# A change to a kernel

A Trainium2 kernel in Tile. Each change is traced through the code before it is run; then its result is given, and at the end why.

## The inputs

From the reference program:

~~~python
D_MODEL = 1024
BATCH = 1
SEQ = 1024
DEPTH = 1
HEAD_DIM = 64
RET_HEADS = 8
ATTN_HEADS = 8
ATTN_KV_HEADS = 2
ATTN_GROUP = ATTN_HEADS // ATTN_KV_HEADS
RET_WIDTH = RET_HEADS * HEAD_DIM
ATTN_WIDTH = ATTN_HEADS * HEAD_DIM
KV_WIDTH = ATTN_KV_HEADS * HEAD_DIM
MIX_WIDTH = RET_WIDTH + ATTN_WIDTH
IN_PROJ_WIDTH = 4 * RET_WIDTH + ATTN_WIDTH + 2 * KV_WIDTH
CHUNK = 128
WINDOW = 128
BLOCK = 128
PLE_DIM = 256
FFN_HIDDEN = ((8 * D_MODEL + 767) // 768) * 256
ALPHA = (2.0 * DEPTH) ** 0.25
BETA = (8.0 * DEPTH) ** -0.25
LN_EPS = 1e-5
GN_EPS = 1e-5
NEG_INF = -1e30
kernel_name = "hybrid_retention_swa_deepnorm_encoder"
_drawn_inputs = setup_inputs
def setup_inputs(seed: int = 0) -> dict:
    key = jax.random.key(seed)
    ks = jax.random.split(key, 18)
    nrm = lambda k, shape, scale: jax.random.normal(k, shape, jnp.float32) * scale
    base_log2 = -5.0 - jnp.arange(RET_HEADS, dtype=jnp.float32)
    return {
        "x": nrm(ks[0], (BATCH, SEQ, D_MODEL), 1.0),
        "p": nrm(ks[1], (DEPTH, BATCH, SEQ, PLE_DIM), 1.0),
        "w_in": nrm(ks[2], (DEPTH, D_MODEL, IN_PROJ_WIDTH), D_MODEL ** -0.5),
        "ret_decay_fwd": base_log2[None] + nrm(ks[3], (DEPTH, RET_HEADS), 0.1),
        "ret_decay_bwd": base_log2[None] + nrm(ks[4], (DEPTH, RET_HEADS), 0.1),
        "ret_gn_gain": 1.0 + nrm(ks[5], (DEPTH, RET_WIDTH), 0.02),
        "attn_sink": nrm(ks[6], (DEPTH, ATTN_HEADS), 0.5),
        "w_out": nrm(ks[7], (DEPTH, MIX_WIDTH, D_MODEL), BETA * MIX_WIDTH ** -0.5),
        "ln1_gain": 1.0 + nrm(ks[8], (DEPTH, D_MODEL), 0.02),
        "ln1_bias": nrm(ks[9], (DEPTH, D_MODEL), 0.02),
        "w_ffn_gate": nrm(ks[10], (DEPTH, D_MODEL, FFN_HIDDEN), D_MODEL ** -0.5),
        "w_ffn_up": nrm(ks[11], (DEPTH, D_MODEL, FFN_HIDDEN), D_MODEL ** -0.5),
        "w_ffn_down": nrm(ks[12], (DEPTH, FFN_HIDDEN, D_MODEL), BETA * FFN_HIDDEN ** -0.5),
        "w_ple_proj": nrm(ks[13], (DEPTH, PLE_DIM, D_MODEL), BETA * PLE_DIM ** -0.5),
        "w_ple_gate": nrm(ks[14], (DEPTH, D_MODEL, D_MODEL), D_MODEL ** -0.5),
        "ln2_gain": 1.0 + nrm(ks[15], (DEPTH, D_MODEL), 0.02),
        "ln2_bias": nrm(ks[16], (DEPTH, D_MODEL), 0.02),
    }
def setup_inputs(seed=0):
    import zlib
    import numpy as np
    out = dict(_drawn_inputs(seed))
    spreads = {}
    factors = {'ret_gn_gain': 8.0,
     'attn_sink': 8.0,
     'ln1_gain': 2.96,
     'ln1_bias': 2.809,
     'ln2_gain': 2.864,
     'ln2_bias': 2.858}
    for name, (base, spread) in spreads.items():
        noise = np.random.default_rng([zlib.crc32(name.encode()), seed]).standard_normal(out[name].shape)
        drawn = base * np.exp(spread * noise) if base else spread * noise
        out[name] = __import__('jax').numpy.asarray(drawn.astype(out[name].dtype))
    for name, factor in factors.items():
        out[name] = (out[name] * factor).astype(out[name].dtype)
    return out
~~~

## The kernel

This version passes the check below.

~~~python
import concourse.bass as bass
import concourse.tile as tile
from concourse import mybir
F32 = mybir.dt.float32
F32R = mybir.dt.float32r
AF = mybir.ActivationFunctionType
ALU = mybir.AluOpType
AX = mybir.AxisListType
PSUM = bass.MemoryType.PSUM
P = 128
S = 1024
D = 1024
KT = D // P
NT = S // P
HF = 512
NPAIR = 4
HID = 2816
NHID = HID // P
ALPHA = 2.0 ** 0.25
EPS = 1e-5
NKT = 3 * P
C_ID, C_DP, C_DN, C_MF, C_MB, C_BD = 0, 128, 256, 384, 512, 640
C_QF, C_QB, C_BASE = 768, 896, 1024
C_KF, C_KB, C_MH, C_TWO = 1408, 1409, 1410, 1411
C_W = 1412
def layer(tc, xT, xn, w_first, w_mt, w_rv, w_out, w_pg, w_pe, pT, w_gu, w_dn,
          consts, dec_b, dec_c, sink, gng, lnp, out):
    nc = tc.nc
    act, dve, pool, pe, sp = nc.scalar, nc.vector, nc.gpsimd, nc.tensor, nc.sync
    import contextlib
    es = contextlib.ExitStack()
    ent = es.enter_context
    cp = ent(tc.tile_pool(name="cp", bufs=1))
    big = ent(tc.tile_pool(name="big", bufs=1))
    wp = ent(tc.tile_pool(name="wp", bufs=4))
    ps = ent(tc.tile_pool(name="ps", bufs=2, space=PSUM))
    uid = [0]
    def nm(s):
        uid[0] += 1
        return f"{s}{uid[0]}"
    def bank(tag, shape=(P, HF)):
        return ps.tile(list(shape), F32, tag=tag, bufs=NB[tag], name=nm("b" + tag))
    NB = {"mm": 2, "s": 2, "t": 2, "o": 2}
    ring = [t for k in range(4) for t in NB if k < NB[t]]
    rot = [0]
    def anybank(shape=(P, HF)):
        rot[0] += 1
        return bank(ring[rot[0] % 8], shape)
    def split(raw, hi, lo):
        act.activation(hi, raw, AF.Copy)
        dve.tensor_tensor(lo, raw, hi.bitcast(F32), ALU.subtract)
    def mm3(o, lh, ll, rh, rl, start, stop):
        pe.matmul(o, lh, rh, start=start, stop=False)
        pe.matmul(o, lh, rl, start=False, stop=False)
        pe.matmul(o, ll, rh, start=False, stop=stop)
    last = {}
    def cmm(key, *args, **kw):
        ins = pe.matmul(*args, **kw)
        if key in last:
            tc.add_manual_dep(ins.ins, last[key], mybir.DependencyInfo(
                mybir.DependencyClass.NoSync, mybir.DependencyReason.DATA), reason="accumulation order")
        last[key] = ins.ins.name
    def rawt(w):
        return wp.tile([P, w], F32, tag="raw", bufs=2, name=nm("raw"))
    def unit(src, pl=None, tag="w", cut=1):
        r = rawt(HF)
        sp.dma_start(r, src)
        t = (pl or wp).tile([P, 2, HF], F32R, tag=tag, bufs=4, name=nm("w"))
        split(r, t[:, 0, :], t[:, 1, :])
        return t
    def unit2(src, pl=None, tag="w"):
        r = rawt(2 * HF)
        sp.dma_start(r, src)
        ts = []
        for i in range(2):
            t = (pl or wp).tile([P, 2, HF], F32R, tag=tag, bufs=4, name=nm("w"))
            split(r[:, i * HF:(i + 1) * HF], t[:, 0, :], t[:, 1, :])
            ts.append(t)
        return ts
    def big8(tag):
        return big.tile([P, 2, S], F32R, tag=tag, bufs=4, name=nm("H"))
    bp = es.enter_context(contextlib.ExitStack())
    bpool = bp.enter_context(tc.tile_pool(name="bp", bufs=1))
    def bt(shape, tag, bufs=None, dt=F32):
        return bpool.tile(list(shape), dt, tag=tag, bufs=bufs, name=nm(tag))
    xr4 = bt([P, 4, S], "rv")
    xraw = [xr4[:, k, :] for k in range(4)] + [bt([P, S], t) for t in ("kdec", "pt", "qq", "av")]
    xs = []
    st = {}
    for (m, h), t in zip([(m, h) for m in range(4) for h in range(2)], [t for t in ("mm", "t", "s", "o") for _ in range(NB[t])]):
        st[m, h] = bank(t)
    wf = []
    for kt in range(KT):
        r = xraw[kt]
        xt = big8(f"H{kt // 4}")
        if kt == 0:
            w0 = rawt(2 * HF)
            sp.dma_start(w0[:, :HF], w_first[0][:, :HF])
            for h in range(2):
                sl = slice(h * HF, (h + 1) * HF)
                sp.dma_start(r[:, sl], xT[kt][:, sl])
            sp.dma_start(w0[:, HF:], w_first[0][:, HF:])
            wf = []
            for j in range(2):
                wt_ = wp.tile([P, 2, HF], F32R, tag="w", bufs=4, name=nm("w"))
                wr = w0[:, j * HF:(j + 1) * HF]
                dve.tensor_copy(wt_[:, 0, :], wr)
                dve.tensor_tensor(wt_[:, 1, :], wr, wt_[:, 0, :].bitcast(F32), ALU.subtract)
                wf.append(wt_)
        else:
            if kt % 2 == 0:
                wf = unit2(w_first[kt // 2])
            sp.dma_start(r, xT[kt])
        w = wf[kt % 2]
        for h in range(2):
            sl = slice(h * HF, (h + 1) * HF)
            split(r[:, sl], xt[:, 0, sl], xt[:, 1, sl])
        xs.append(xt)
        for m, h in ([(m, h) for m in range(4) for h in range(2)] if kt else [(m, h) for h in range(2) for m in range(4)]):
            sl = slice(h * HF, (h + 1) * HF)
            mm3(st[m, h], w[:, 0, m * P:(m + 1) * P], w[:, 1, m * P:(m + 1) * P],
                xt[:, 0, sl], xt[:, 1, sl], kt == 0, kt == KT - 1)
    cst = cp.tile([P, C_W], F32, name="cst")
    sp.dma_start(cst, consts)
    ident = cst[:, C_ID:C_ID + P]
    skb = cp.tile([P, 8], F32, name="skb")
    sp.dma_start(skb, sink.partition_broadcast(P))
    gn = cp.tile([P, 4], F32, name="gn")
    sp.dma_start(gn, gng)
    rr = cp.tile([P, 24], F32, name="rr")
    sp.dma_start(rr[:, 0:16], dec_b.partition_broadcast(P))
    for h in range(2):
        sp.dma_start(rr[64 * h:64 * h + 64, 16:24], dec_c[h].partition_broadcast(64))
    lt = cp.tile([P, 4, 24], F32, name="lt")
    t_, u_, d_, m_ = (lt[:, i, :] for i in range(4))
    pool.tensor_tensor(t_, cst[:, C_TWO:C_TWO + 1].to_broadcast([P, 24]), rr, ALU.pow)
    dve.tensor_scalar(u_, t_, -1.0, 1.0, ALU.mult, ALU.add)
    act.activation(rr, u_, AF.Ln)
    dve.tensor_scalar(d_, u_, 1.0, None, ALU.subtract)
    dve.tensor_scalar(m_, d_, 0.0, None, ALU.is_equal)
    dve.tensor_tensor(d_, d_, m_, ALU.subtract)
    dve.tensor_tensor(rr, rr, m_, ALU.subtract)
    dve.reciprocal(m_, d_)
    dve.tensor_tensor(rr, rr, m_, ALU.mult)
    lg = cp.tile([P, 24], F32, name="lg")
    dve.scalar_tensor_tensor(lg, rr, -1.0, t_, ALU.mult, ALU.mult)
    kd = cp.tile([P, 2, 8], F32, name="kd")
    act.activation(kd[:, 0, :], lg[:, 0:8], AF.Exp, scale=cst[:, C_KF:C_KF + 1])
    act.activation(kd[:, 1, :], lg[:, 8:16], AF.Exp, scale=cst[:, C_KB:C_KB + 1])
    cd = cp.tile([P, 8], F32, name="cd")
    act.activation(cd, lg[:, 16:24], AF.Exp, scale=float(P))
    def slope(i, g):
        return 2.0 ** -(i + 4 * g + 1)
    def ev_rk(b, rk, h):
        act.activation(rk[:, h * HF:(h + 1) * HF], b, AF.Copy, scale=0.125)
    def ev_rq(b, rq, h):
        dve.tensor_copy(rq[:, h * HF:(h + 1) * HF], b)
    def ev_aq(b, qs, h, i):
        sl = slice(h * HF, (h + 1) * HF)
        for g in range(2):
            sc_ = 0.125 / slope(i, g)
            a = slice(64 * g, 64 * g + 64)
            z = slice(64 * (1 - g), 64 * (1 - g) + 64)
            act.activation(qs[g][a, sl], b[a], AF.Copy, scale=sc_)
            dve.scalar_tensor_tensor(qs[g][z, sl], b[a], sc_, qs[g][a, sl].bitcast(F32), ALU.mult, ALU.subtract)
    def new_pair():
        return (bt([P, S], "rkq", 3), bt([P, S], "rkq", 3),
                [bt([P, S], "aq", 3, F32R) for _ in range(2)])
    pairs = [new_pair()]
    k1 = [bt([P, S], f"k1{g}", dt=F32R) for g in range(2)]
    klo = bt([P, S], "klo", dt=F32R)
    for h in range(2):
        ev_rk(st[0, h], pairs[0][0], h)
        ev_rq(st[1, h], pairs[0][1], h)
    for h in range(2):
        sl = slice(h * HF, (h + 1) * HF)
        b = st[2, h]
        for g in range(2):
            a = slice(64 * g, 64 * g + 64)
            z = slice(64 * (1 - g), 64 * (1 - g) + 64)
            act.activation(k1[g][a, sl], b[a], AF.Copy)
            dve.tensor_tensor(klo[a, sl], b[a], k1[g][a, sl].bitcast(F32), ALU.subtract)
            act.activation(k1[g][z, sl], b[a], AF.Copy)
    for h in range(2):
        ev_aq(st[3, h], pairs[0][2], h, 0)
    def mtile(idx, evac):
        w = unit2(w_mt[idx])
        for h in range(2):
            sl = slice(h * HF, (h + 1) * HF)
            b = bank("mm")
            for kt in range(KT):
                c = slice((kt % 4) * P, (kt % 4 + 1) * P)
                wk = w[kt // 4]
                mm3(b, wk[:, 0, c], wk[:, 1, c], xs[kt][:, 0, sl], xs[kt][:, 1, sl], kt == 0, kt == KT - 1)
            evac(b, h)
    av = bt([P, NT, P], "av")
    def ev_av(b, h):
        tmp = bt([P, HF], "ym", 2)
        dve.tensor_copy(tmp, b)
        tb = bank("t", (P, 4, P))
        for j in range(4):
            pe.transpose(tb[:, j, :], tmp[:, j * P:(j + 1) * P], ident)
        act.activation(av[:, 4 * h:4 * h + 4, :], tb, AF.Copy)
    rv = bt([P, NT, HF], "rv")
    def proj_rv():
        wr = []
        for kt in range(KT):
            r = rawt(HF)
            sp.dma_start(r, w_rv[kt])
            t = big.tile([P, 2, HF], F32R, tag="A", bufs=8, name=nm("A")) if kt < 6 else \
                bt([P, 2, HF], ("pt", "qq")[kt - 6], dt=F32R)
            split(r, t[:, 0, :], t[:, 1, :])
            wr.append(t)
        for t in range(NT):
            b = bank("mm")
            c = slice(t * P, (t + 1) * P)
            for kt in range(KT):
                mm3(b, xs[kt][:, 0, c], xs[kt][:, 1, c], wr[kt][:, 0, :], wr[kt][:, 1, :], kt == 0, kt == KT - 1)
            if t % 2:
                dve.tensor_copy(rv[:, t, :], b)
            else:
                act.activation(rv[:, t, :], b, AF.Copy)
    def retention_tables(i):
        qd = bt([P, 2, P], "qd")
        for d, c in ((0, C_QF), (1, C_QB)):
            act.activation(qd[:, d, :], cst[:, c:c + P], AF.Exp, scale=lg[:, 16 + 4 * d + i:17 + 4 * d + i])
        dt = bt([P, 2, P], "dt")
        for h in range(2):
            e = bt([P, 2, P], "sc", 3)
            act.activation(e[:, 0, :], cst[:, C_DP:C_DP + P], AF.Exp, scale=lg[:, 2 * i + h:2 * i + h + 1])
            act.activation(e[:, 1, :], cst[:, C_DN:C_DN + P], AF.Exp, scale=lg[:, 8 + 2 * i + h:9 + 2 * i + h])
            pool.tensor_tensor(e, e, cst[:, C_MF:C_MF + 2 * P].rearrange("p (a b) -> p a b", a=2), ALU.mult)
            pool.tensor_tensor(dt[:, h, :], e[:, 0, :], e[:, 1, :], ALU.add)
        return qd, dt
    def retention(i, y):
        rk, rq, _ = pairs[i]
        qd, dt = retention_tables(i)
        A = [bt([P, NT - 1, P], f"kv{d}") for d in range(2)]
        for hh in range(2):
            tb = bank("t", (P, 4, P))
            for j in range(4):
                n = 4 * hh + j
                pe.transpose(tb[:, j, :], rk[:, n * P:(n + 1) * P], ident)
            kdec = bt([P, 2, 4, P], "kdec")
            for d in range(2):
                dve.tensor_tensor(
                    kdec[:, d].rearrange("p n (h e) -> p n h e", h=2),
                    tb.rearrange("p n (h e) -> p n h e", h=2),
                    kd[:, d, 2 * i:2 * i + 2].unsqueeze(1).unsqueeze(3).to_broadcast([P, 4, 2, 64]),
                    ALU.mult)
            for d in range(2):
                b = bank("t", (P, 4, P))
                js = [j for j in range(4) if 4 * hh + j != (7, 0)[d]]
                for j in js:
                    n = 4 * hh + j
                    pe.matmul(b[:, j, :], kdec[:, d, j, :], rv[:, n, i * P:(i + 1) * P], start=True, stop=True)
                j0, j1 = js[0], js[-1] + 1
                dve.tensor_tensor(A[d][:, 4 * hh + j0 - d:4 * hh + j1 - d, :], b[:, j0:j1, :],
                                  cst[:, C_BD:C_BD + P].unsqueeze(1).to_broadcast([P, j1 - j0, P]), ALU.mult)
        for n in range(1, 7):
            dve.scalar_tensor_tensor(A[0][:, n, :], A[0][:, n - 1, :], cd[:, i:i + 1], A[0][:, n, :], ALU.mult, ALU.add)
            k = 6 - n
            dve.scalar_tensor_tensor(A[1][:, k, :], A[1][:, k + 1, :], cd[:, 4 + i:5 + i], A[1][:, k, :], ALU.mult, ALU.add)
        yms = []
        for hh in range(2):
            sl = slice(hh * HF, (hh + 1) * HF)
            pt = bt([P, 2, 4, P], "pt")
            for h in range(2):
                b = bank("s", (P, 4, P))
                for j in range(4):
                    c = slice((4 * hh + j) * P, (4 * hh + j + 1) * P)
                    pe.matmul(b[:, j, :], rk[64 * h:64 * h + 64, c], rq[64 * h:64 * h + 64, c], start=True, stop=True)
                dve.tensor_tensor(pt[:, h], b, dt[:, h, :].unsqueeze(1).to_broadcast([P, 4, P]), ALU.mult)
            qq = bt([P, 2, 4, P], "qq")
            for d in range(2):
                dve.tensor_tensor(qq[:, d], rq[:, sl].rearrange("p (n c) -> p n c", n=4),
                                  qd[:, d, :].unsqueeze(1).to_broadcast([P, 4, P]), ALU.mult)
            o = bank("o", (P, 4, P))
            for j in range(4):
                n = 4 * hh + j
                cr = [(qq[:, d, j, :], A[d][:, (n - 1, n)[d], :]) for d in range(2) if n != (0, 7)[d]]
                def inner(h, start, stop):
                    e = slice(64 * h, 64 * h + 64)
                    cmm(("r", i, hh), o[:, j, e], pt[:, h, j, :], rv[:, n, i * P + 64 * h:i * P + 64 * h + 64],
                              start=start, stop=stop)
                if len(cr) == 2:
                    cmm(("r", i, hh), o[:, j, :], *cr[0], start=True, stop=False)
                    inner(0, False, False)
                    inner(1, False, False)
                    cmm(("r", i, hh), o[:, j, :], *cr[1], start=False, stop=True)
                else:
                    for h in range(2):
                        e = slice(64 * h, 64 * h + 64)
                        cmm(("r", i, hh), o[:, j, e], cr[0][0], cr[0][1][:, e], start=True, stop=False)
                        inner(h, False, True)
            og = o.rearrange("p n (h e) -> p (n h) e", h=2)
            sm = bt([P, 3, 8], "sm", 2)
            dve.tensor_reduce(sm[:, 0, :], og, AX.X, ALU.add, negate=True)
            ym = bt([P, 8, 64], "ym", 2)
            dve.scalar_tensor_tensor(ym, sm[:, 0, :].unsqueeze(2).to_broadcast([P, 8, 64]), 1.0 / 64, og, ALU.mult, ALU.add)
            sq = bt([P, 8, 64], "sq", 2)
            act.activation(sq, ym, AF.Square)
            dve.tensor_reduce(sm[:, 1, :], sq, AX.X, ALU.add)
            dve.tensor_scalar(sm[:, 1, :], sm[:, 1, :], 1.0 / 64, EPS, ALU.mult, ALU.add)
            pool.tensor_tensor(sm[:, 2, :], sm[:, 1, :], cst[:, C_MH:C_MH + 1].to_broadcast([P, 8]), ALU.pow)
            dve.tensor_tensor(ym, ym, sm[:, 2, :].unsqueeze(2).to_broadcast([P, 8, 64]), ALU.mult)
            yms.append(ym.rearrange("p (n h) e -> p n (h e)", h=2))
        def tail():
            for hh in range(2):
                tb = bank("t", (P, 4, P))
                for j in range(4):
                    pe.transpose(tb[:, j, :], yms[hh][:, j, :], ident)
                act.activation(y[:, hh * HF:(hh + 1) * HF].rearrange("p (n c) -> p n c", n=4), tb, AF.Copy,
                               scale=gn[:, i:i + 1])
        return tail
    def attention(i, y):
        qs = pairs[i][2]
        sts, os = {}, {}
        def block(n):
            hh, j = divmod(n, 4)
            if j == 0:
                sts[hh] = bt([P, 4, 4, 2], "st", 2)
            st_ = sts[hh]
            lo, hi = max(n - 1, 0), min(n + 2, NT)
            nk = (hi - lo) * P
            tc0 = C_BASE + (lo - n + 1) * P
            qc = slice(n * P, (n + 1) * P)
            sc = [bt([P, NKT + 4], "sc", 3) for _ in range(2)]
            for g in range(2):
                pool.tensor_copy(sc[g][:, nk:nk + 1], skb[:, 2 * i + g:2 * i + g + 1])
            for g in range(2):
                a = slice(64 * g, 64 * g + 64)
                b = bank("s")
                pe.matmul(b[:, :nk], qs[g][:, qc], k1[g][:, lo * P:hi * P], start=True, stop=False)
                pe.matmul(b[:, :nk], qs[g][a, qc], klo[a, lo * P:hi * P], start=False, stop=True)
                dve.tensor_tensor_reduce(sc[g][:, :nk], cst[:, tc0:tc0 + nk], b[:, :nk], slope(i, g),
                                         skb[:, 2 * i + g:2 * i + g + 1], ALU.add, ALU.max, st_[:, 0, j, g:g + 1])
            dve.tensor_scalar(st_[:, 1, j, :], st_[:, 0, j, :], -1.0, None, ALU.mult)
            for g in range(2):
                act.activation(sc[g][:, :nk + 1], sc[g][:, :nk + 1], AF.Exp, bias=st_[:, 1, j, g:g + 1],
                               accum_out=st_[:, 2, j, g:g + 1])
            pts = []
            for g in range(2):
                tb = bank("t", (P, 4, P))
                for kb in range(hi - lo):
                    pe.transpose(tb[:, kb, :], sc[g][:, kb * P:(kb + 1) * P], ident)
                p_ = bt([P, 3, P], "ptr", 4)
                act.activation(p_[:, :hi - lo, :], tb[:, :hi - lo, :], AF.Copy)
                pts.append(p_)
            return lo, hi, pts
        def pv(n, lo, hi, pts):
            hh, j = divmod(n, 4)
            if j == 0:
                os[hh] = bank("o", (P, 4, P))
            for kb in range(hi - lo):
                for g in range(2):
                    cmm(("a", i, hh), os[hh][64 * g:64 * g + 64, j, :], av[:, lo + kb, 64 * g:64 * g + 64],
                        pts[g][:, kb, :], start=kb == 0, stop=kb == hi - lo - 1)
        def finish(hh):
            yv = y[:, hh * HF:(hh + 1) * HF].rearrange("p (n c) -> p n c", n=4)
            act.activation(yv, os[hh], AF.Copy)
            st_ = sts[hh]
            dve.reciprocal(st_[:, 3], st_[:, 2])
            rb = bt([P, 4, 2, 64], "sq", 2)
            pool.tensor_copy(rb, st_[:, 3].unsqueeze(3).to_broadcast([P, 4, 2, 64]))
            tb = bank("t", (P, 4, P))
            for j in range(4):
                pe.transpose(tb[:, j, :], rb[:, j].rearrange("p g e -> p (g e)"), ident)
            dve.tensor_tensor(yv, yv, tb, ALU.mult)
        held = None
        for n in range(NT):
            got = block(n)
            if held is not None:
                pv(n - 1, *held)
                if n == 5:
                    finish(0)
            held = got
        def tail():
            pv(NT - 1, *held)
            finish(1)
        return tail
    ys = [None] * 8
    def ytile(k):
        ys[k] = big.tile([P, S], F32, tag="A", bufs=8, name=nm("y"))
        return ys[k]
    def project(i):
        pr = new_pair()
        pairs.append(pr)
        mtile(3 * i - 2, lambda b, h: ev_rk(b, pr[0], h))
        mtile(3 * i - 1, lambda b, h: ev_rq(b, pr[1], h))
        mtile(3 * i, lambda b, h: ev_aq(b, pr[2], h, i))
    def ev_rg(i):
        def f(b, h):
            s = bt([P, HF], "sq", 2)
            sl = slice(h * HF, (h + 1) * HF)
            act.activation(s, b, AF.Silu)
            dve.tensor_tensor(ys[2 * i][:, sl], ys[2 * i][:, sl], s, ALU.mult)
        return f
    def gate(i):
        mtile(10 + i, ev_rg(i))
    mtile(0, ev_av)
    ta = attention(0, ytile(1))
    proj_rv()
    ta()
    tr = retention(0, ytile(0))
    project(1)
    tr()
    for i in range(1, NPAIR):
        tr = retention(i, ytile(2 * i))
        ta = attention(i, ytile(2 * i + 1))
        if i < 3:
            project(i + 1)
            ta()
            tr()
            gate(i - 1)
        else:
            gate(2)
            ta()
            tr()
            gate(3)
    bp.close()
    cpool = ent(tc.tile_pool(name="cpool", bufs=1, reuse_waits="tile"))
    def ct(shape, tag, bufs=None, dt=F32):
        return cpool.tile(list(shape), dt, tag=tag, bufs=bufs, name=nm(tag))
    order = [0, 1, 2, 3, 4, 5, 7, 6]
    yT = []
    for n, k in enumerate(order):
        t = big8(f"H{n // 4}")
        split(ys[k], t[:, 0, :], t[:, 1, :])
        yT.append(t)
    def load_ln(k):
        r = []
        for j in range(2):
            g = ct([P, D], "ln", 2)
            sp.dma_start(g, lnp[2 * k + j].partition_broadcast(P))
            r.append(g)
        return r
    accs, stts = [], []
    def load_x(t):
        if t == 2:
            xr = [ct([P, HF], "sg", 2) for _ in range(2)]
        else:
            r = rawt(D)
            xr = [r[:, h * HF:(h + 1) * HF] for h in range(2)]
        for h in range(2):
            sp.dma_start(xr[h], xn[t, h])
        return xr
    def zpart(t, h, b, xr):
        dve.scalar_tensor_tensor(accs[t][:, h * HF:(h + 1) * HF], xr[h], ALPHA, b, ALU.mult, ALU.add)
        ln_stats(t, h)
    def ln_stats(t, h):
        dve.bn_stats(stts[t][:, 6 * h:6 * h + 6], accs[t][:, h * HF:(h + 1) * HF])
    def ln_rstd(t):
        stt = stts[t]
        dve.bn_aggr(stt[:, 12:14], stt[:, 0:12])
        dve.tensor_scalar(stt[:, 14:15], stt[:, 13:14], EPS, None, ALU.add)
        pool.tensor_tensor(stt[:, 15:16], stt[:, 14:15], cst[:, C_MH:C_MH + 1], ALU.pow)
    def ln1_apply(t):
        stt = stts[t]
        ln_rstd(t)
        dve.scalar_tensor_tensor(accs[t], accs[t], stt[:, 12:13], ln1[0], ALU.subtract, ALU.mult)
        dve.scalar_tensor_tensor(accs[t], accs[t], stt[:, 15:16], ln1[1], ALU.mult, ALU.add)
    hT = [None, None]
    def to_hT(t):
        hh = hT[t // 4]
        tt = slice((t % 4) * P, (t % 4 + 1) * P)
        for q in range(2):
            tb = anybank((P, 4, P))
            for j in range(4):
                k = 4 * q + j
                pe.transpose(tb[:, j, :], accs[t][:, k * P:(k + 1) * P], ident)
            act.activation(hh[:, 0, 4 * q:4 * q + 4, tt], tb, AF.Copy)
            dve.tensor_tensor(hh[:, 1, 4 * q:4 * q + 4, tt], tb, hh[:, 0, 4 * q:4 * q + 4, tt].bitcast(F32), ALU.subtract)
        act.activation(accs[t], accs[t], AF.Copy, scale=ALPHA)
    wo = []
    for kt in range(4):
        wo.append(unit2(w_out[kt], *((wp, "w") if kt < 2 else (cpool, "u"))))
    wbig = ct([P, 4, 2, 2, HF], "h1", dt=F32R)
    for kt in range(4):
        r = rawt(2 * HF)
        sp.dma_start(r, w_out[4 + kt])
        for j in range(2):
            split(r[:, j * HF:(j + 1) * HF], wbig[:, kt, j, 0, :], wbig[:, kt, j, 1, :])
        wo.append([wbig[:, kt, j] for j in range(2)])
    def outp(b, t, h, kt):
        c = slice(t * P, (t + 1) * P)
        w = wo[kt][h]
        mm3(b, yT[kt][:, 0, c], yT[kt][:, 1, c], w[:, 0, :], w[:, 1, :], kt == 0, kt == KT - 1)
    def new_acc():
        accs.append(big.tile([P, D], F32, tag="A", bufs=8, name=nm("acc")))
        stts.append(ct([P, 16], "stt", 8))
    bs = {(t, h): bank(ring[2 * t + h]) for t in range(4) for h in range(2)}
    for kt in range(KT):
        for t in range(4):
            for h in range(2):
                outp(bs[t, h], t, h, kt)
    ln1 = load_ln(0)
    for t in range(4):
        new_acc()
        xr = load_x(t)
        for h in range(2):
            zpart(t, h, bs[t, h], xr)
    hT[0] = ct([P, 2, KT, HF], "h0", dt=F32R)
    for t in range(4, NT):
        new_acc()
        bb = [anybank() for _ in range(2)]
        for kt in range(KT):
            for h in range(2):
                outp(bb[h], t, h, kt)
        ln1_apply(t - 4)
        to_hT(t - 4)
        xr = load_x(t)
        for h in range(2):
            zpart(t, h, bb[h], xr)
    for t in range(4, NT):
        ln1_apply(t)
    hT[1] = ct([P, 2, KT, HF], "h1", dt=F32R)
    for t in range(4, NT):
        to_hT(t)
    def ple(h):
        sl = slice(h * HF, (h + 1) * HF)
        wpg = []
        for k in range(4):
            wpg += unit2(w_pg[h, k], *((wp, "w") if k % 2 == 0 else (cpool, "u")))
        wpe = big8("H1")
        r = ct([P, D], "ln", 2)
        sp.dma_start(r, w_pe[h])
        split(r, wpe[:, 0, :], wpe[:, 1, :])
        for t in range(NT):
            r = ct([P, 2 * P], "pr", 2)
            sp.dma_start(r, pT[t])
            pt = ct([P, 2, 2 * P], "p", 1, F32R)
            split(r, pt[:, 0, :], pt[:, 1, :])
            hh = hT[t // 4]
            tt = slice((t % 4) * P, (t % 4 + 1) * P)
            b2 = anybank()
            for k in range(2):
                c = slice(k * P, (k + 1) * P)
                mm3(b2, pt[:, 0, c], pt[:, 1, c], wpe[:, 0, k * HF:(k + 1) * HF], wpe[:, 1, k * HF:(k + 1) * HF], k == 0, k == 1)
            b = anybank()
            for kt in range(KT):
                w = wpg[kt]
                mm3(b, hh[:, 0, kt, tt], hh[:, 1, kt, tt], w[:, 0, :], w[:, 1, :], kt == 0, kt == KT - 1)
            sg = ct([P, HF], "sg", 2)
            act.activation(sg, b, AF.Sigmoid)
            dve.tensor_tensor(sg, sg, b2, ALU.mult)
            dve.tensor_tensor(accs[t][:, sl], accs[t][:, sl], sg, ALU.add)
    groups = [list(range(2 * g, 2 * g + 2)) for g in range(9)] + [list(range(18, 22))]
    def gate_up(j):
        wg = unit2(w_gu[j, 0])
        wu = unit2(w_gu[j, 1], cpool, "u")
        at = big8("H0")
        for h in range(2):
            sl = slice(h * HF, (h + 1) * HF)
            bb = []
            for w in (wg, wu):
                b = anybank()
                for kt in range(KT):
                    c = slice((kt % 4) * P, (kt % 4 + 1) * P)
                    wk = w[kt // 4]
                    mm3(b, wk[:, 0, c], wk[:, 1, c], hT[h][:, 0, kt, :], hT[h][:, 1, kt, :], kt == 0, kt == KT - 1)
                bb.append(b)
            sg = ct([P, HF], "sg", 2)
            act.activation(sg, bb[0], AF.Silu)
            dve.tensor_tensor(sg, sg, bb[1], ALU.mult)
            split(sg, at[:, 0, sl], at[:, 1, sl])
        return at
    def down_w(j):
        r = ct([P, D], "ln", 2)
        sp.dma_start(r, w_dn[j])
        t = big8("H1")
        split(r, t[:, 0, :], t[:, 1, :])
        return t
    def down(ats, wds, last):
        n = len(ats)
        for t in range(NT):
            c = slice(t * P, (t + 1) * P)
            for h in range(2):
                sl = slice(h * HF, (h + 1) * HF)
                b = anybank()
                for k in range(n):
                    mm3(b, ats[k][:, 0, c], ats[k][:, 1, c], wds[k][:, 0, sl], wds[k][:, 1, sl], k == 0, k == n - 1)
                dve.tensor_tensor(accs[t][:, sl], accs[t][:, sl], b, ALU.add)
                if last:
                    ln_stats(t, h)
            if last and t:
                ln2_apply(t - 1)
        if last:
            ln2_apply(NT - 1)
    def ln2_apply(t):
        ln_rstd(t)
        stt = stts[t]
        if t == NT - 1:
            for h in range(2):
                sl = slice(h * HF, (h + 1) * HF)
                a = accs[t][:, sl]
                dve.scalar_tensor_tensor(a, a, stt[:, 12:13], ln2[0][:, sl], ALU.subtract, ALU.mult)
                dve.scalar_tensor_tensor(a, a, stt[:, 15:16], ln2[1][:, sl], ALU.mult, ALU.add)
                sp.dma_start(out[t][:, sl], a)
        else:
            dve.scalar_tensor_tensor(stt[:, 14:15], stt[:, 12:13], -1.0, stt[:, 15:16], ALU.mult, ALU.mult)
            a = accs[t]
            act.activation(a, a, AF.Identity, bias=stt[:, 14:15], scale=stt[:, 15:16])
            dve.tensor_tensor(a, a, ln2[0], ALU.mult)
            pool.tensor_tensor(a, a, ln2[1], ALU.add)
            sp.dma_start(out[t], a)
    prev = None
    for g, grp in enumerate(groups):
        ats = [gate_up(j) for j in grp]
        if prev is not None:
            down(*prev, False)
        prev = (ats, [down_w(j) for j in grp])
        if g == 0:
            ple(0)
        elif g == 1:
            ple(1)
    ln2 = load_ln(1)
    down(*prev, True)
    es.close()
def const_table():
    import numpy as np
    c = np.zeros((P, C_W), np.float32)
    s = np.arange(P, dtype=np.float32)[:, None]
    k = np.arange(P, dtype=np.float32)[None, :]
    c[:, C_ID:C_ID + P] = np.eye(P)
    c[:, C_DP:C_DP + P] = np.maximum(k - s, 0)
    c[:, C_DN:C_DN + P] = np.maximum(s - k, 0)
    c[:, C_MF:C_MF + P] = k >= s
    c[:, C_MB:C_MB + P] = k <= s
    c[:, C_BD:C_BD + P] = (k // 64) == (s // 64)
    c[:, C_QF:C_QF + P] = k + 1
    c[:, C_QB:C_QB + P] = P - k
    d = np.abs(np.arange(NKT, dtype=np.float32)[None, :] - P - s)
    c[:, C_BASE:C_BASE + NKT] = np.where(d <= P, -d, np.float32(-1e33))
    c[:, C_KF] = P - 1 - s[:, 0]
    c[:, C_KB] = s[:, 0]
    c[:, C_MH] = -0.5
    c[:, C_TWO] = 2.0
    return c
def kernel(**inputs):
    import numpy as np
    import concourse.bacc as bacc
    from concourse.bass_utils import run_bass_kernel_spmd
    a = {k: np.asarray(v) for k, v in inputs.items()}
    w = a["w_in"][0]
    RQ, RK, RV, RG, AQ, AK, AV = 0, 512, 1024, 1536, 2048, 2560, 2688
    def cols(c, n=P):
        return w[:, c:c + n]
    def aqt(i):
        return np.concatenate([cols(AQ + 64 * i, 64), cols(AQ + 64 * (4 + i), 64)], axis=1)
    def mt(m):
        return m.reshape(KT, P, P).transpose(1, 0, 2).reshape(P, KT * P)
    x = a["x"][0]
    wo = a["w_out"][0]
    rows = []
    for i in range(4):
        rows.append(wo[i * P:(i + 1) * P])
        rows.append(np.concatenate([wo[512 + 64 * i:576 + 64 * i], wo[768 + 64 * i:832 + 64 * i]], axis=0))
    mts = [mt(cols(AV))]
    for i in range(1, 4):
        mts += [mt(cols(RK + i * P)), mt(cols(RQ + i * P)), mt(aqt(i))]
    mts += [mt(cols(RG + i * P)) for i in range(4)]
    wg, wu = a["w_ffn_gate"][0], a["w_ffn_up"][0]
    df, db = a["ret_decay_fwd"][0], a["ret_decay_bwd"][0]
    sk = a["attn_sink"][0]
    arrays = {
        "xT": x.T.reshape(KT, P, S),
        "xn": x.reshape(NT, P, 2, HF).transpose(0, 2, 1, 3),
        "w_first": np.concatenate([cols(RK), cols(RQ), cols(AK), aqt(0)], axis=1).reshape(4, 2, P, HF).transpose(0, 2, 1, 3).reshape(4, P, 2 * HF),
        "w_mt": np.stack(mts),
        "w_rv": cols(RV, 512).reshape(KT, P, HF),
        "w_out": np.stack([rows[k] for k in (0, 1, 2, 3, 4, 5, 7, 6)]),
        "w_pg": a["w_ple_gate"][0].reshape(4, 2, P, 2, HF).transpose(3, 0, 2, 1, 4).reshape(2, 4, P, 2 * HF),
        "w_pe": a["w_ple_proj"][0].reshape(2, P, 2, HF).transpose(2, 1, 0, 3).reshape(2, P, 2 * HF),
        "pT": a["p"][0, 0].reshape(NT, P, 2, P).transpose(0, 3, 2, 1).reshape(NT, P, 2 * P),
        "w_gu": np.stack([np.stack([mt(wg[:, j * P:(j + 1) * P]), mt(wu[:, j * P:(j + 1) * P])]) for j in range(NHID)]),
        "w_dn": a["w_ffn_down"][0].reshape(NHID, P, D),
        "consts": const_table(),
        "dec_b": np.concatenate([df, db]),
        "dec_c": np.stack([np.concatenate([df[h::2], db[h::2]]) for h in range(2)]),
        "sink": np.stack([sk[:4], sk[4:]], axis=1).reshape(8),
        "gng": a["ret_gn_gain"][0].reshape(4, P).T,
        "lnp": np.concatenate([a["ln1_gain"], a["ln1_bias"], a["ln2_gain"], a["ln2_bias"]], axis=0),
    }
    nc = bacc.Bacc("TRN2", target_bir_lowering=False, num_devices=1, dynamic_dma_scratch_size=1024)
    feed, args = {}, {}
    for k, v in arrays.items():
        v = np.ascontiguousarray(v)
        feed["in_" + k] = v
        args[k] = nc.dram_tensor("in_" + k, v.shape, mybir.dt.from_np(v.dtype), kind="ExternalInput").ap()
    args["out"] = nc.dram_tensor("out_y", (NT, P, D), F32, kind="ExternalOutput").ap()
    with tile.TileContext(nc) as tc:
        layer(tc, **args)
    r = run_bass_kernel_spmd(nc, [feed], core_ids=[0])
    return r.results[0]["out_y"].reshape(1, S, D)
~~~

## The check

Each version is built for the chip and then run in the instruction-level simulator with its race detector on. The run must end, and the outputs must be finite and agree with the reference within bounds. A version can fail by a data race, a semaphore race, a deadlock, NaN or inf, wrong values, a read of memory that it has not written, or a refusal by the build. The simulator fills memory that was never written with NaN and refuses most reads of bytes that still belong to an earlier tile. Tile gives a tile its slot at its first write; tiles of one tag take their slots in the order in which the code first writes them, while other ready work may be reordered; a deadlock over slots is found when the kernel is built.

## Change 1, to the kernel above

~~~diff
--- before.py
+++ after.py
@@ -40,7 +40,7 @@
         return f"{s}{uid[0]}"
     def bank(tag, shape=(P, HF)):
         return ps.tile(list(shape), F32, tag=tag, bufs=NB[tag], name=nm("b" + tag))
-    NB = {"mm": 2, "s": 2, "t": 2, "o": 2}
+    NB = {"mm": 1, "s": 3, "t": 2, "o": 2}
     ring = [t for k in range(4) for t in NB if k < NB[t]]
     rot = [0]
     def anybank(shape=(P, HF)):
~~~

### Trace

1. The diff has one hunk. `NB` goes from two slots per tag to `"mm": 1, "s": 3`, with "t" and "o" unchanged. It touches `bufs=NB[tag]` in `bank`, the list `ring`, `anybank`, the `zip` that fills `st`, `bs`, and the direct `bank("mm")` and `bank("s")` calls.

2. PSUM space: 1+3+2+2 = 8 slots. Shapes (P, 512) and (P, 4, 128) in fp32 are 2048 bytes per partition each. The Trainium skill ("PSUM — Partial Sum Buffer") gives 8 banks of 2 KiB per partition, so the total fits exactly.

3. `ring`: k=0 gives mm, s, t, o; k=1 gives s, t, o; k=2 gives s; k=3 gives nothing. So `ring` = [mm, s, t, o, s, t, o, s], 8 entries, and `% 8` stays in range.

4. First projection. The tag list is [mm, t, t, s, s, s, o, o], 8 entries for 8 keys: st[0,0]=mm, st[0,1]=t, st[1,0]=t, st[1,1]=s, st[2,0]=s, st[2,1]=s, st[3,0]=o, st[3,1]=o. All eight accumulate from kt=0 to kt=7, and each tag's count equals its slots. At kt=0 the write order is h-outer, but every tile finds a free slot. The evacuations write fresh SBUF tiles and need no bank. `rkq` holds 2 of 3 slots, `aq` 2 of 3.

5. `mtile(0, ev_av)`. Does h=0 get the single mm slot? It waits on `ev_rk(st[0, 0], ...)`, which depends only on the first projection. At h=1 it waits on `dve.tensor_copy(tmp, b)` of h=0. `tmp` is the first "ym" tile and that copy needs no PE work after h=0. `tb` takes "t", freed by the reads of st[0,1] and st[1,0].

6. `proj_rv`, t=0..7. Bank t waits for the copy of bank t-1 into `rv[:, t-1, :]`. `rv` shares tag "rv" with `xr4`, released after the splits of kt 0..3. The `wr` tiles are six "A" slots plus y1, 7 of 8, and "pt" and "qq", held until t=7. No copy into `rv` needs one of them.

7. `project(1)`: can an evacuation wait for an SBUF slot that needs a later mm bank? `mtile(1)` writes rk1 into the third `rkq` slot. `mtile(2)` writes rq1, which needs rk0 released; its last readers are the score matmuls in `retention(0)`, earlier in the code and on "s" banks. `mtile(3)` writes two `aq` tiles; the second needs one of pair 0 released, last read in `block(7)` of `attention(0)`. None of these readers uses "mm". For i=2 and 3 `retention(i-1)` and `attention(i-1)` likewise precede the call.

8. Weights in `mtile`: `w` holds two "w" slots across h=0 and h=1, and is released after h=1. The next `unit2` uses the other two slots. The mm evacuation needs no "w" slot, so no cycle forms.

9. `gate(i)`: `ev_rg` takes an "sq" tile and reads `ys[2 * i]`. `gate(0)` reads y0, written by `tr()` of pair 0; `gate(2)` reads y4, written in trip i=2; `gate(3)` follows `tr()` of pair 3. Earlier "sq" tiles are `sq` in retention, `rb` in `finish` and `s` in `ev_rg`, released by `tensor_reduce`, by transposes into "t" banks and by the multiply. `gate(2)` precedes `ta()`, but `finish(1)` needs nothing from it beyond an "sq" slot, which the multiply frees.

10. `bank("s")` in retention and attention gains a slot. Each tile opens with `start=True` in its own bank, and the readers cover only written columns.

11. `bs` uses ring[0..7]: mm 1, s 3, t 2, o 2, all live across kt, matching the slots. They are freed by `zpart` for t=0..3, in ring order.

12. Loop t=4..7, with `rot` starting at 0. Trip 4: `bb` = ring[1]=s, ring[2]=t; `to_hT(0)` takes o, s. Trip 5: `bb` = t, o; `tb` = ring[7]=s, ring[0]=mm. Trip 6 repeats trip 4 and trip 7 repeats trip 5. `bb` is held over `to_hT`; in trip 4 "s" has two live of three, and the mm `tb` is freed by its own two copies. Eight consecutive calls always cover each tag exactly `NB` times.

13. Later calls start at rot 17. `to_hT(4..7)`, `ple`, `gate_up` and `down` hold at most two consecutive banks jointly (`b2` with `b`, `bb[0]` with `bb[1]`). "mm" occurs once per eight, so no pair needs two mm slots. The previous mm tile is eight calls back, and its readers precede in the code.

14. Slot reuse is ordered by Tile's release of each tile after all its accessors, and two live tiles never share a bank. No instruction, operand or accumulation flag changes.

15. No fault was found. The riskiest spots are the two places with eight live banks, closed by `for _ in range(NB[t])` and `if k < NB[t]`, and the single mm slot, whose evacuations never depend on a later mm tile. The version should pass, with less overlap in `mtile`.

Verdict before the run: it passes the check (chance of passing: 92 in 100).

### Result

The version deadlocked.

~~~text
DeadlockException: Deadlock detected!
Tile ln1253_8859 (needed by I-8860, InstDMACopy from kernel.py::435) is waiting for a slot of tag 'ln' of pool 'cpool' (bufs=2); all of that tag's slots are held by ln1249_8849, ln1251_8854.
Tile H1250_8851 (needed by I-8852, InstActivation from kernel.py::50) is waiting for a slot of tag 'H1' of pool 'big' (bufs=4); all of that tag's slots are held by H1174_8195, H1176_8200, H1246_8841, H1248_8846.
Tile H1209_8473 (needed by I-8527, InstActivation from kernel.py::50) is waiting for a slot of tag 'H0' of pool 'big' (bufs=4); all of that tag's slots are held by H1137_7827, H1150_7954, H1183_8219, H1196_8346.
Tile sg1225_8651 (needed by I-8652, InstActivation from kernel.py::564) is waiting for a slot of tag 'sg' of pool 'cpool' (bufs=2); all of that tag's slots are held by sg1212_8524, sg1215_8579.
Tile bmm1236_8767 (needed by I-8768, InstMatmult from kernel.py::53) is waiting for a slot of tag 'mm' of pool 'ps' (bufs=1); all of that tag's slots are held by bmm1227_8681.
Tile bt1259_8931 (needed by I-8932, InstMatmult from kernel.py::53) is waiting for a slot of tag 't' of pool 'ps' (bufs=2); all of that tag's slots are held by bt1223_8601, bt1256_8878.
Tile bo1260_8946 (needed by I-8947, InstMatmult from kernel.py::53) is waiting for a slot of tag 'o' of pool 'ps' (bufs=2); all of that tag's slots are held by bo1224_8626, bo1257_8893.
Tile bs1261_8969 (needed by I-8970, InstMatmult from kernel.py::53) is waiting for a slot of tag 's' of pool 'ps' (bufs=3); all of that tag's slots are held by bs1226_8656, bs1255_8863, bs1258_8908.
If the tiles on a line above must be live at the same time, raise bufs= for their tag or give some of them another tag.
  line 692, in kernel: with tile.TileContext(nc) as tc:
~~~

## Trying a fix

In the last group, [18..21], four `gate_up` calls precede `down` of group [16, 17]. "H0" has four slots: H1137 and H1150 belong to [16, 17], H1183 and H1196 to 18 and 19. H1209 (20) therefore waits for that later `down`. Its splits hold sg1212 and sg1215, so sg1225 (21) waits, leaving bt1223, bo1224, bs1226 and bmm1227 unread. The eighth bank of `down` is bmm1236, and bmm1227 holds the only "mm" slot: a cycle. The hunk line with `"mm": 1` removed the second slot that let `down` pass. A repair must let no `gate_up` wait for a later `down`. Eleven groups of two do so whatever the ring's phase; shifting the ring would only move the collision.

~~~diff
--- before.py
+++ after.py
@@ -546,5 +546,5 @@
             dve.tensor_tensor(sg, sg, b2, ALU.mult)
             dve.tensor_tensor(accs[t][:, sl], accs[t][:, sl], sg, ALU.add)
-    groups = [list(range(2 * g, 2 * g + 2)) for g in range(9)] + [list(range(18, 22))]
+    groups = [list(range(2 * g, 2 * g + 2)) for g in range(11)]
     def gate_up(j):
         wg = unit2(w_gu[j, 0])
~~~

At most two groups of two are live, so the four slots of "H0" and of "H1" suffice, and from the third group on a new group's "H0" slots come from a `down` earlier in the code. Each bank's readers then also precede its reuse, even with one "mm" slot. All 22 hidden tiles are still covered once. No space is added. One extra `down` regroups the fp32 sums, which should stay within bounds; the remaining risk is a fault hidden behind this deadlock. Chance of passing: 93 in 100.

The patched version passed the check.

The run confirms that with eleven groups of two the build finds no deadlock and the outputs agree; the patched version was not run on a chip. The patch cures the fault for the check and keeps all of `NB`. It gives up the four-tile accumulation in PSUM, for one more `down` pass over `accs`. The cause's "shifting the ring would only move the collision" is false: at positions 1 to 4 `gate_up(21)` would hold s, t, o, s and leave every tag a free slot. So "A repair must let no `gate_up` wait for a later `down`" is too strict: it is enough that the later `down` can pass.

## Why change 1 failed

The rule comes from the code and the message: where the "H0" slots make `gate_up(21)` stall, `down` must overtake it, so every tag that `down` draws needs a slot which the stalled call does not hold. In the original kernel the four banks held were one of two slots in each tag, so one slot of each stayed free. The four-member group already made `gate_up` wait for a `down` written after it; the second "mm" slot kept that from closing into a cycle.

On a chip. The build stops while the instructions are being ordered, so no program exists and nothing reaches a chip.

The trace in hindsight. Step 13 went wrong at "The previous mm tile is eight calls back, and its readers precede in the code." The sentence is true, but a reader earlier in the code need not be able to finish. Steps 5 to 9 asked whether an evacuation waits for an SBUF slot; step 13 did not ask this of `gate_up`.

The printed loop shows it. `ats = [gate_up(j) for j in grp]` stands before `down(*prev, False)`, and the last group has four members, so 2 + 4 "H0" tiles exceed `bufs=4`. With "sg" at two slots, `gate_up(21)` stalls. Counting `rot` (24, plus 84 for 21 `gate_up` calls, plus multiples of 16) puts its banks at positions 5, 6, 7 and 0, which include "mm".

Step 13's "hold at most two consecutive banks jointly" is false, because four are held there. Step 15's "whose evacuations never depend on a later mm tile" is false as well: the last "mm" tile of `gate_up(21)` can be read only after `down` has passed its own "mm" tiles. The patched version takes away the wait itself, since with groups of two each "H0" slot is, from the third group on, freed by a `down` earlier in the code. The counts in steps 2 to 4, 11 and 12 hold.

To carry over. When a PSUM tag in a rotating ring loses a slot, count the live tiles of each SBUF tag in the pipelined loops, the uneven last group included. Where an earlier stage stalls until a later one frees a slot, list the banks the stalled stage holds and check that each tag the later stage draws keeps a free slot.
